# A change to a kernel

A Trainium2 kernel in raw Bass. Each change is traced through the code before it is run; then its result is given, and at the end why.

## The inputs

From the reference program:

~~~python
D_MODEL = 1024
BATCH = 1
SEQ = 256
DEPTH = 2
HEAD_DIM = 64
NSA_HEADS = 4
DIFF_HEADS = 4
FOX_HEADS = 8
NSA_WIDTH = NSA_HEADS * HEAD_DIM
DIFF_WIDTH = DIFF_HEADS * HEAD_DIM
FOX_WIDTH = FOX_HEADS * HEAD_DIM
MIX_WIDTH = NSA_WIDTH + DIFF_WIDTH + FOX_WIDTH
NSA_KV_HEADS = 1
NSA_GROUP = NSA_HEADS // NSA_KV_HEADS
NSA_BRANCHES = 3
CMP_BLOCK = 32
CMP_STRIDE = 16
CMP_HIDDEN = 256
SLC_BLOCK = 64
SLC_TOPK = 16
WINDOW = 512
DIFF_QK_DIM = HEAD_DIM // 2
DIFF_V_DIM = HEAD_DIM
D_FF = 2752
PLE_DIM = 256
ROPE_THETA = 10000.0
QUERY_BLOCK = 128
SLC_QUERY_BLOCK = 32
LN_EPS = 1e-5
NEG_BIG = -1e30
DEEPNORM_ALPHA = (2.0 * DEPTH) ** 0.25
DEEPNORM_BETA = (8.0 * DEPTH) ** -0.25
IN_SPLITS = (
    NSA_WIDTH,
    6 * NSA_KV_HEADS * HEAD_DIM,
    NSA_BRANCHES * NSA_HEADS,
    2 * DIFF_HEADS * DIFF_QK_DIM,
    2 * DIFF_HEADS * DIFF_QK_DIM,
    DIFF_HEADS * DIFF_V_DIM,
    FOX_WIDTH, FOX_WIDTH, FOX_WIDTH,
    FOX_HEADS,
)
IN_COLS = sum(IN_SPLITS)
N_MOD = 9
def setup_inputs(seed=0):
    out = dict(first_inputs(seed))
    for name, value in second_inputs(seed + 1).items():
        if name != "x":
            out[name + "_2"] = value
    return out
def setup_inputs(seed=0):
    import zlib
    import numpy as np
    out = dict(_drawn_inputs(seed))
    spreads = {}
    factors = {'fox_b_f': 51.448,
     'nsa_pos_k': 200.0,
     'nsa_pos_v': 200.0,
     'nsa_phi_k1': 28.798,
     'nsa_phi_k2': 28.361,
     'diff_lambda': 5.678,
     'diff_subln_g': 176.418,
     'ple_b_gate': 22.853,
     'conv_pw1_b_2': 8.0,
     'conv_dw_b_2': 6.09,
     'conv_ln_g_2': 3.005,
     'conv_ln_b_2': 8.0,
     'conv_pw2_b_2': 5.129,
     'attn_sink_2': 8.0,
     'nsa_phi_v1': 3.256,
     'nsa_phi_v2': 2.95}
    for name, (base, spread) in spreads.items():
        noise = np.random.default_rng([zlib.crc32(name.encode()), seed]).standard_normal(out[name].shape)
        drawn = base * np.exp(spread * noise) if base else spread * noise
        out[name] = __import__('jax').numpy.asarray(drawn.astype(out[name].dtype))
    for name, factor in factors.items():
        out[name] = (out[name] * factor).astype(out[name].dtype)
    return out
~~~

## The kernel

This version passes the check below. Parts that the changes do not touch are left out, as marked.

~~~python
import math
from contextlib import ExitStack
import numpy as np
import concourse.bass as bass
from concourse import mybir
P = 128
D = 1024
KT = D // P
S = 256
ST = S // P
DEPTH = 2
FF = 2816
FT = FF // P
Q = 512
RING = 11
STEPS = 11
LOOPS = FT // STEPS
AHEAD = 8
GROUPS = 18
NEG = -1e30
ALPHA = (2.0 * DEPTH) ** 0.25
CMP_BLOCK, CMP_STRIDE = 32, 16
NC = (S - CMP_BLOCK) // CMP_STRIDE + 1
HID = 256
# ... lines 25 to 31 stand in the diff
CONV_BATCHES = (4, 4, 4, 6)
PAD = (TAPS - 1) // 2
NMOD = 9
PITCH = 32
# ... lines 36 to 39 left out
AX = mybir.AxisListType
(T_CMP, T_KSLC, T_KWIN, T_FORGET, T_NQ, T_DQ, T_DK, T_FQ, T_FK) = (0, 1, 2, 3, 4, 6, 8, 10, 14)
PROJ_SCALE = [1.0, 1.0, 64 ** -0.5, 32 ** -0.5, 1.0, 64 ** -0.5, 64 ** -0.5, 1.0, 1.0]
V_SLC, V_WIN, V_DIFF, V_FOX, V_ALL = 0, 64, 128, 384, 896
# ... lines 44 to 61 left out
    def put(name, a, rows=slice(0, P)):
# ... lines 63 to 91 left out
    seen = (ends[None, None, :] <= np.arange(S).reshape(ST, P).T[:, :, None])
# ... lines 93 to 122 left out
def stream():
# ... lines 124 to 157 left out
    for l in range(DEPTH):
# ... lines 159 to 161 left out
        if l == 0:
            halves = [(t, a) for t in range(KT) for a in range(2)]
            for at, (t, a) in enumerate(halves):
                if not CONV_FILLS[t][a] or not any(CONV_FILLS[m][b] for m, b in halves[:at]):
                    yield ("up_half", ("conv", 0), (t, a), 2, False)
                if CONV_FILLS[t][a]:
# ... lines 168 to 171 left out
                    first = 2 if at + 1 < len(halves) else 0
# ... lines 173 to 191 left out
    before = kinds.index("conv")
# ... lines 193 to 197 left out
def lay_weights(inp):
    def matrix(key):
        kind, l = key
        if kind == "w_in":
# ... lines 202 to 205 left out
            last = np.zeros((D, P), np.float32)
# ... lines 207 to 211 left out
        if kind == "w_out":
            return inp["w_out"][l]
        if kind == "ple":
            return inp["ple_w_gate"][l]
# ... lines 216 to 222 stand in the diff
        q = w[:, :D].reshape(D, 2, 2, 4, 64).transpose(0, 1, 3, 2, 4).reshape(D, D)
        return np.concatenate([w[:, D:D + 256], q], axis=1)
    def gate_up(key):
        kind, l = key
        if kind in ("ffn1", "ffn2"):
            out = []
            for n in ("gate", "up"):
                w = np.zeros((D, FF), np.float32)
# ... lines 231 to 246 left out
    total = sum(n for *_, n, _ in items)
# ... lines 248 to 301 left out
class Seen:
    def __init__(self):
        self.at = {}
    def __call__(self, sem, n=1):
        self.at[sem.name] = self.at.get(sem.name, 0) + n
        return self.at[sem.name]
    def now(self, sem):
        return self.at.get(sem.name, 0)
def build(nc, weights, consts, norms, x_in, tokens_in, ctx_in, out, n_quarters):
    place, width = columns()
    RAW = raw_quarters()
    BATCHES = fill_batches()
# ... lines 314 to 323 left out
    with ExitStack() as stack:
        def sb(name, shape, dt=F32):
            return stack.enter_context(nc.sbuf_tensor(name, shape, dt))
        def sem(name):
            return stack.enter_context(nc.semaphore(name))
        ps = stack.enter_context(nc.psum_tensor("ps", [P, 8, 512], F32))
# ... lines 330 to 332 left out
        hidden = sb("hidden", [P, FT, 512])
        h_split = sb("h_split", [P, 2, 2, 512])
        x = sb("x", [P, KT, 512])
        zh = sb("zh", [P, KT, 512])
        zl = sb("zl", [P, KT, 512])
# ... lines 338 to 355 left out
        ident_r = sb("ident_r", [P, P])
        low_r = sb("low_r", [P, P])
        high_r = sb("high_r", [P, P])
# ... lines 359 to 361 left out
        lam_t = sb("lam_t", [P, 64])
        lam_s = sb("lam_s", [P, 4])
        subg = sb("subg", [P, 64])
        neg_max = sb("neg_max", [P, 32, 2])
# ... lines 366 to 371 stand in the diff
        mean_var = sb("mean_var", [P, ST, 2])
        root = sb("root", [P, ST])
        unit = sb("unit", [P, ST, 2])
# ... lines 375 to 378 left out
        def carve(start, *shape):
            return carve_of(hidden[:].rearrange("p a b -> p (a b)"), start, *shape)
        proj = carve(0, 10, S)
        val = carve(4608, ST, V_ALL)
        probs = carve(6400, 3, 512)
        probs_t = carve(7936, 2, 512)
        heads = carve(8960, ST, D)
        forget = carve(11008, S)[0:8]
        norm_gb = carve(8960, 2, 4, S)
        fl = carve(6400, 4, S)[0:8]
        hid_r = carve(7424, S)[0:2 * NC]
        pc_t = carve(7680, ST, P)
        phi_s = carve(7680, HID)
# ... lines 392 to 394 left out
        conv_in = carve(0, KT, 2, S + 2 * PAD)
        conv_out = carve(KT * 2 * (S + 2 * PAD), KT, 512)
        side = carve(KT * 2 * (S + 2 * PAD) + KT * 512, 4, 512)
        side_before = [sum(SIDES[:n]) for n in range(KT)]
# ... lines 399 to 404 stand in the diff
            return (zl if low else zh)[:, 2 * n:2 * n + 2, S:512] if n < 2 else h_split[:, low, n - 2, :].rearrange("p (a s) -> p a s", a=2)
        def k_split(n, low):
            return (zl if low else zh)[:, 4 + 2 * n:6 + 2 * n, S:512]
        def c(name, rows=slice(0, P)):
            s, w = place[name]
            return cst[rows, s:s + w]
        def r(ap):
            return ap.bitcast(F32R)
# ... lines 413 to 447 left out
        in_ready = sem("in_ready")
        sig_ready = sem("sig_ready")
        res_ready = sem("res_ready")
        dve_step = sem("dve_step")
# ... lines 452 to 454 left out
        proj_ready = sem("proj_ready")
# ... lines 456 to 460 left out
        swapped = sem("swapped")
        rope_ready = sem("rope_ready")
# ... lines 463 to 479 left out
        qk_low = sem("qk_low")
# ... lines 481 to 491 left out
        score_ready = sem("score_ready")
        max_ready = sem("max_ready")
        exp_done = sem("exp_done")
# ... lines 495 to 500 stand in the diff
        rms_act = sem("rms_act")
        heads_whole = sem("heads_whole")
        heads_turned = sem("heads_turned")
        heads_ready = sem("heads_ready")
# ... lines 505 to 549 left out
        def y_tile(T, d):
            return ps[:, d, :] if T == 512 else ps[:, 4 + d // 2, d % 2 * S:d % 2 * S + S]
        def tokens(t, first=0, n=4):
# ... lines 553 to 579 left out
        def score_bank(j):
            return (0, 1, 2, 7)[j % 4]
        def flat(z):
            return z[:].rearrange("p a b -> p (a b)")
        def mixer_jobs():
            jobs = []
            for t in range(ST):
                for i in range(4):
                    maps = [(T_DQ + n, T_DK + n, 32 * i, 32, V_DIFF + 64 * (2 * n + i // 2), None) for n in range(2)]
                    jobs.append((t, maps, "diff0" if i % 2 == 0 else "diff1", 256 + 64 * (i // 2)))
                for kind, kt, vc in (("slc", T_KSLC, V_SLC), ("win", T_KWIN, V_WIN)):
                    for i in range(2):
                        maps = [(T_NQ + n, kt, 64 * i, 64, vc, None) for n in range(2)]
                        jobs.append((t, maps, kind, 64 * i))
                for m in range(2):
                    for i in range(2):
                        maps = [(T_FQ + 2 * m + n, T_FK + 2 * m + n, 64 * i, 64, V_FOX + 64 * (4 * m + 2 * n + i),
                                 4 * m + 2 * n + i) for n in range(2)]
# ... lines 598 to 604 stand in the diff
                sp.dma_start(raw[:, n, :], source).then_inc(landed[n], 16)
            def slot_free(q, lap=None):
                before = q - RING
                if before in AMID:
# ... lines 609 to 639 left out
        class PE:
# ... lines 641 to 656 left out
                            m = nc.tensor.transpose(ps[:, 4 + n, t * S + i * P:t * S + i * P + P], x[:, 2 * n + i, t * P:t * P + P], c("ident"))
# ... lines 658 to 660 left out
            def mm(self, out, lhsT, rhs, first, last, **kw):
                return nc.tensor.matmul(out, lhsT, rhs, start=first, stop=last, **kw)
# ... lines 663 to 698 left out
            def tile(self, o, T, lap=None, coming=None):
                self.group([(o, True)], T, lap, coming)
# ... lines 701 to 807 left out
            def turn_rows(self, bank):
                if self.turns == self.fills:
                    return
                if self.turns:
                    self.pe.wait_ge(cols_taken, self.turns)
                self.turns += 1
                self.pe.wait_ge(rows_taken, self.turns)
                n = 2 * BATCHES[self.turns - 1]
                for i in range(4):
                    m = self.mm(ps[:, bank, n * i:n * i + n], row_buf[:, i * P:i * P + P], c("row_sel")[:, 0:n], True, True)
                m.then_inc(rows_turned, 1)
# ... lines 819 to 876 left out
                    return nc.tensor.transpose(ps[:, 4 + k // 2, at:at + P], tokens_block(t, k), c("ident"))
# ... lines 878 to 932 left out
            def mixer(self, l):
# ... lines 934 to 953 left out
                def swap(t, name, bank):
                    self.mm(ps[:, bank, :], c(name), proj[:, t:t + 2, :], True, True).then_inc(swapped, 1)
# ... lines 956 to 990 left out
                    m = nc.tensor.transpose(ps[:, 6, 2 * NC * h:2 * NC * h + 2 * NC], hid_r[:, h * P:h * P + P], c("ident", slice(0, 2 * NC))[:, 0:2 * NC])
# ... lines 992 to 1029 left out
                    m = nc.tensor.transpose(ps[:, 7, t * P:t * P + P], sc[:, t, :, :].rearrange("p a b -> p (a b)"), c("ident"))
# ... lines 1031 to 1039 left out
                pe.wait_ge(qk_low, lo0 + 7)
                if l == 0:
                    pe.wait_ge(masks_ready, 3)
                def scores(first):
                    if first == 2:
                        pe.wait_ge(cmp_taken, l + 1)
                        pe.wait_ge(qk_low, seen(qk_low, 8))
                    pair = (first, first + 1)
# ... lines 1048 to 1050 left out
                    for m in range(2):
                        for n, (a, b) in enumerate(((high_at, high_at), (low_at, high_at), (high_at, low_at))):
                            for j in pair:
                                qt, kt, p0, wd, _, _ = JOBS[j][1][m]
                                rows = slice(p0, p0 + wd)
                                self.mm(ps[:, score_bank(j), m * S:m * S + kw], r(a(qt)[rows, 0, own]), r(b(kt)[rows, 0, 0:kw]),
                                        m == 0 and n == 0, False, skip_group_check=True)
                    for j in pair:
                        for m in range(2):
                            p0, wd, _, fh = JOBS[j][1][m][2:]
                            rows = slice(p0, p0 + wd)
                            if fh is not None:
                                self.mm(ps[:, score_bank(j), m * S:m * S + kw], r(pick_r[rows, fh:fh + 1].broadcast_to([64, P])), r(forget_r[rows, 0:kw]),
                                        False, False, skip_group_check=True)
                    for j in pair:
                        both = ps[:, score_bank(j), :].rearrange("p (m k) -> p m k", m=2)[:, :, t * P:kw]
                        self.mm(both, r(ident_r[:]), r(low_r[:].unsqueeze(1).broadcast_to([P, 2, P])), False, True,
                                skip_group_check=True).then_inc(score_ready, 1)
                def blocks(j):
                    t, maps, _, _ = JOBS[j]
                    return [(m, kb, m * S + kb * P, v) for m, (_, _, _, _, v, _) in enumerate(maps) for kb in range(t + 1)]
                self.jobs(len(JOBS), 2, scores, blocks, lambda j, kb, v: val[:, kb, v:v + 64], lambda j: JOBS[j][0] + 1)
                pe.wait_ge(out_taken, seen.now(out_taken))
                self.stream(10)
                self.fill(7, 4)
                self.turn_heads()
                self.fills_out()
                self.rows_product(KT, lambda k: (zh[:, k, 0:S], zl[:, k, 0:S]), lambda k: None)
            def values(self, o, rows):
                for a in range(4):
                    h, lo = self.quarter()
                    for t in rows:
                        for i in range(2):
                            k = 2 * a + i
                            at = 256 * (t - rows[0])
# ... lines 1086 to 1092 stand in the diff
                    if j < n and j % 2 == 0:
                        if j >= 4:
                            pe.wait_ge(exp_done, e0 + maps * (j - 2))
                        scores(j)
                    if 2 <= j <= n + 1:
                        a = j - 2
                        pe.wait_ge(exp_done, e0 + maps * (a + 1))
                        if a >= 2:
                            pe.wait_ge(probs_t_ready, p0 + a - 1)
                        for i, (m, kb, at, v) in enumerate(blocks(a)):
                            o = nc.tensor.transpose(ps[:, 3 + a % 2, i * P:i * P + P], probs[:, a % 3, at:at + P], c("ident"))
                        o.then_inc(turned, 1)
                    if j >= 3:
                        a = j - 3
# ... lines 1107 to 1118 stand in the diff
            def turn_heads(self):
                pe, seen = self.pe, self.seen
                pe.wait_ge(heads_whole, seen(heads_whole))
                for t in range(ST):
                    for b in range(2):
                        for i in range(4):
                            o = nc.tensor.transpose(ps[:, 2 * t + b, i * P:i * P + P], heads[:, t, (4 * b + i) * P:(4 * b + i) * P + P], c("ident"))
                        o.then_inc(heads_turned, 1)
                pe.wait_ge(in_ready, seen(in_ready, 4))
            def square_product(self, T, coming=None):
                for d in range(KT):
                    self.tile(y_tile(T, d), T, coming=coming if d == 0 else None)
            def residual(self, T, g):
                pass
            def conv(self):
                pe, seen = self.pe, self.seen
                coming = self.coming_input(512)
                for n in range(KT):
                    for a in range(2):
                        if n >= 2 and a == 0:
                            pe.wait_ge(conv_taken, seen.now(conv_taken) + n - 1)
# ... lines 1140 to 1158 left out
                coming = self.coming_input(S)
# ... lines 1160 to 1163 left out
            def attention(self):
                pe, seen = self.pe, self.seen
                i0 = seen.now(in_ready)
                p0, r0 = seen.now(proj_ready), seen.now(rope_ready)
                seen(in_ready, 2 * KT)
                def swap(n):
                    pe.wait_ge(proj_ready, p0 + n + 3)
                    if n >= 2:
                        pe.wait_ge(rope_ready, r0 + n)
                    self.mm(ps[:, 5 - n % 2, :], c("swapax"), q_at[:, 2 * n:2 * n + 2, :], True, True).then_inc(swapped, 1)
# ... lines 1174 to 1176 left out
                for a in range(4):
                    h, lo = self.quarter()
                    for t in range(4):
                        for i in range(2):
                            k = 2 * a + i
                            m = self.mm3(ps[:, 6 + t // 2, 256 * (t % 2):256 * (t % 2) + 256], self.z(k, slice(t * P, t * P + P)),
                                         (h[:, i * 256:i * 256 + 256], lo[:, i * 256:i * 256 + 256]), k == 0 and t % 2 == 0, k == KT - 1,
                                         skip_group_check=True)
                    self.done(m)
                    if a == 0:
                        pe.wait_ge(proj_ready, p0 + 2)
                        self.mm(ps[:, 4, :], c("swapax"), k_at[:, :, 0:S], True, True).then_inc(swapped, 1)
                self.fills_out()
                for n in range(KT):
                    self.tile(ps[:, n // 2, n % 2 * S:n % 2 * S + S], S)
                    if n in (2, 4, 6):
                        if n == 4:
                            pe.wait_ge(rope_ready, r0 + 1)
                        swap(n // 2 - 1)
                seen(proj_ready, 6), seen(rope_ready, 5), seen(qk_low, 6), seen(val_ready, 1)
                l0 = seen.now(qk_low) - 6
                assert self.turns == self.fills
                def late_fill(a):
                    f, part, half = a // 4, a // 2 % 2, a % 2
                    if f > LATE_FILLS:
                        return
                    for i in range(4):
                        k = 4 * part + i
                        at = self.q + KT * f + k
                        assert RAW[at]
                        pe.wait_ge(landed[at % RING], 16 * (at // RING + 1))
                        m = self.mm(ps[32 * i:32 * i + 32, 6, 256 * half:256 * half + 256], cs[:, k, 10 - 2 * f:42 - 2 * f], raw[:, at % RING, 256 * half:256 * half + 256],
# ... lines 1209 to 1245 stand in the diff
        @block.tensor
        def _(pe):
            stages(PE(pe))
        class Act:
# ... lines 1250 to 1258 left out
            def f(self, out, in_, func, **kw):
                return nc.scalar.activation(out, in_, func, **kw)
            def start(self):
                self.act.wait_ge(x_landed, 16)
            def high(self, lap=None):
# ... lines 1264 to 1275 left out
                self.f(r(high[:, q % RING, :]), raw[:, q % RING, :], ACT.Copy).then_inc(high_ready, 1)
# ... lines 1277 to 1283 left out
            def split_x(self, T):
                if self.q:
                    self.ahead()
                for k in range(KT):
                    if self.q and k % 2 == 0:
                        self.act.wait_ge(res_ready, self.seen(res_ready))
                    self.f(r(zh[:, k, 0:T]), x[:, k, 0:T], ACT.Copy).then_inc(norm_ready, 1)
                self.seen(in_ready, KT * T // S)
                if self.q:
                    for n in range(4):
                        self.act.wait_ge(tokens_turned, n + 1)
                        self.f(x[:, n:KT:4, S:512], y_bank(n), ACT.Copy).then_inc(tokens_copied, 1)
                if not self.q:
# ... lines 1297 to 1300 left out
                    for dst, src in ((ident_r, "ident"), (low_r, "low"), (high_r, "high")):
                        self.f(r(dst[:]), c(src), ACT.Copy).then_inc(masks_ready, 1)
                    self.f(cs[:, :, 10:12], c("csil").rearrange("p (k c) -> p k c", k=KT), ACT.Silu).then_inc(cs_ready, 1)
            def ffn(self, T, rms=False):
                act, seen = self.act, self.seen
                h0 = seen(hidden_ready, RING if seen.now(hidden_ready) == 0 else 0)
                self.ahead()
                self.take_rows()
                s0, n0, q0 = self.s, self.n, self.q
# ... lines 1310 to 1330 left out
            def take_rows(self):
                if self.taken == self.fills:
                    return
                self.act.wait_ge(quarter_done, self.rows_at + RING)
                if self.taken:
                    self.act.wait_ge(rows_turned, self.taken)
                self.taken += 1
                self.f(row_buf[:], self.rows, ACT.Copy).then_inc(rows_taken, 1)
# ... lines 1339 to 1485 left out
                def exps(j, b):
                    t, maps, _, _ = JOBS[j]
                    for m in range(2):
                        self.f(probs[:, b, m * S:m * S + (t + 1) * P], ps[:, score_bank(j), m * S:m * S + (t + 1) * P], ACT.Exp,
                               bias=neg_max[:, j, m:m + 1], accum_out=sums[:, j, m:m + 1]).then_inc(exp_done, 1)
# ... lines 1491 to 1502 left out
            def jobs(self, n, exps):
                act, seen = self.act, self.seen
                m0, t0 = seen.now(max_ready), seen.now(turned)
                for j in range(n):
                    act.wait_ge(max_ready, m0 + j + 1)
                    if j >= 3:
                        act.wait_ge(turned, t0 + j - 2)
                    exps(j, j % 3)
                seen(max_ready, n), seen(turned, n)
            def turn_heads(self):
                act, seen = self.act, self.seen
                for t in range(ST):
                    for b in range(2):
                        act.wait_ge(heads_turned, seen(heads_turned))
                        self.f(r(zh[:, 4 * b:4 * b + 4, t * P:t * P + P]), ps[:, 2 * t + b, :].rearrange("p (k q) -> p k q", k=4),
                               ACT.Copy).then_inc(heads_ready, 1)
                seen(in_ready, 2 * ST)
# ... lines 1520 to 1531 left out
            def conv(self):
# ... lines 1533 to 1579 left out
                for k in range(KT):
                    act.wait_ge(scaled_ready, seen(scaled_ready))
                    self.f(conv_out[:, k, :], conv_out[:, k, :], ACT.Silu, bias=c("conv_ln_b")[:, k:k + 1]).then_inc(act_step, 1)
                    act.wait_ge(act_step, seen(act_step))
                    self.f(r(zh[:, k, :]), conv_out[:, k, :], ACT.Copy).then_inc(norm_ready, 1)
                seen(in_ready, KT)
                self.by_tile = True
            def attention(self):
# ... lines 1588 to 1591 left out
                def high_of(n):
                    act.wait_ge(rope_ready, seen(rope_ready))
                    self.f(r(q_pair(n, 0)), q_at[:, 2 * n:2 * n + 2, :], ACT.Copy).then_inc(qk_high, 1)
                through(4)
                for d in range(2):
                    self.f(k_at[:, d, :], ps[:, d, :], ACT.Copy).then_inc(proj_ready, 1)
                self.ahead()
                through(4)
                for i in range(2):
                    ins = self.f(v_at[:, 2 * i:2 * i + 2, :], ps[:, 6 + i, :], ACT.Copy)
                ins.then_inc(val_ready, 1)
                act.wait_ge(rope_ready, seen(rope_ready))
                for d in range(2):
                    self.f(r(k_split(d, 0)), k_at[:, d, :].rearrange("p (a s) -> p a s", a=2), ACT.Copy).then_inc(qk_high, 1)
                self.ahead()
                for n in range(4):
                    through(4)
                    self.f(q_at[:, 2 * n:2 * n + 2, :], ps[:, n, :], ACT.Copy, scale=64 ** -0.5).then_inc(proj_ready, 1)
# ... lines 1610 to 1628 stand in the diff
                self.root_first()
                for k in range(KT):
                    act.wait_ge(res_ready, seen(res_ready))
# ... lines 1632 to 1637 left out
        class Dve:
# ... lines 1639 to 1657 left out
            def link(self, ins):
                self.steps += 1
                ins.then_inc(dve_step, 1)
                self.dve.wait_ge(dve_step, self.steps)
            def low(self, lap=None):
# ... lines 1663 to 1668 left out
                self.tt(r(low[:, q % RING, :]), raw[:, q % RING, :], high[:, q % RING, :], ALU.subtract).then_inc(low_ready, 1)
# ... lines 1670 to 1676 left out
            def tt(self, out, a, b, op):
                return nc.vector.tensor_tensor(out, a, b, op)
            def stt(self, out, a, s, b, op0, op1):
                return nc.vector.scalar_tensor_tensor(out, a, s, b, op0, op1)
            def ts(self, out, a, s1, s2, op0, op1=None):
                return nc.vector.tensor_scalar(out, a, s1, s2, op0, op1) if op1 is not None else nc.vector.tensor_scalar(out, a, s1, None, op0)
# ... lines 1683 to 1881 left out
            def rotate(self, x2, bank, name):
                cos, sin = (c(f"{name}_{n}").unsqueeze(1).broadcast_to([P, 2, S]) for n in ("cos", "sin"))
                v, seen = self.dve, self.seen
                v.wait_ge(swapped, seen(swapped))
                t = tmp[:, 0, :].rearrange("p (a s) -> p a s", a=2)
                self.tt(t, ps[:, bank, :].rearrange("p (a s) -> p a s", a=2), sin, ALU.mult)
                self.link(self.tt(x2, x2, cos, ALU.mult))
                self.tt(x2, x2, t, ALU.add).then_inc(rope_ready, 1)
                v.wait_ge(rope_ready, seen(rope_ready))
# ... lines 1891 to 1997 left out
                def maxima(j, b):
                    t = JOBS[j][0]
                    nc.vector.tensor_reduce(neg_max[:, j, :], ps[:, score_bank(j), :].rearrange("p (m k) -> p m k", m=2)[:, :, 0:(t + 1) * P],
                                            AX.X, ALU.max, negate=True).then_inc(max_ready, 1)
                def take(j, b):
                    t, maps, kind, at = JOBS[j]
                    self.link(nc.vector.reciprocal(coef[:, j, :], sums[:, j, :]))
                    if kind in ("slc", "win"):
                        h = at // 64
                        self.link(self.tt(coef[:, j, :], coef[:, j, :], g[:, t, h:4:2, 1 if kind == "slc" else 2], ALU.mult))
                    if kind == "diff1":
                        self.link(self.ts(coef[:, j, :], coef[:, j, :], lam_s[:, 2:3], None, ALU.mult))
                    one = heads[:, t, at:at + 64]
                    dst = bass.AP(one.tensor, one.offset, [list(one.ap[0]), [P, 2], [1, 64]])
                    src = ps[:, 5 + b, 0:2 * P].rearrange("p (m d) -> p m d", m=2)[:, :, 0:64]
                    cf = coef[:, j, :].unsqueeze(2).broadcast_to([P, 2, 64])
                    v.wait_ge(out_ready, seen(out_ready))
                    if kind in ("fox", "diff0"):
                        self.tt(dst, src, cf, ALU.mult).then_inc(out_taken, 1)
                    else:
                        half = tmp[:, 0, 0:P].rearrange("p (m d) -> p m d", m=2)
                        self.tt(half, src, cf, ALU.mult).then_inc(out_taken, 1)
                        v.wait_ge(out_taken, self.taken0 + j + 1)
                        self.link(self.tt(dst, dst, half, ALU.add))
                def copy(j, b):
                    n = 2 * (JOBS[j][0] + 1) * P
                    nc.vector.tensor_copy(probs_t[:, b, 0:n], ps[:, 3 + b, 0:n]).then_inc(probs_t_ready, 1)
# ... lines 2025 to 2043 left out
            def turn_heads(self):
                v, seen = self.dve, self.seen
                for t in range(ST):
                    for b in range(2):
                        v.wait_ge(heads_ready, seen(heads_ready))
                        rows = slice(t * P, t * P + P)
                        self.tt(r(zl[:, 4 * b:4 * b + 4, rows]), ps[:, 2 * t + b, :].rearrange("p (k q) -> p k q", k=4),
                                zh[:, 4 * b:4 * b + 4, rows], ALU.subtract).then_inc(in_ready, 1)
            def last_product(self):
                self.by_tile, self.paired = True, False
            def jobs(self, n, maxima, copy, take):
                v, seen = self.dve, self.seen
                s0, t0 = seen.now(score_ready), seen.now(turned)
                self.taken0 = seen.now(out_taken)
                for j in range(n + 3):
                    if j < n:
                        v.wait_ge(score_ready, s0 + j + 1)
                        maxima(j, j % 3)
                    if 2 <= j <= n + 1:
                        v.wait_ge(turned, t0 + j - 1)
                        copy(j - 2, (j - 2) % 2)
                    if j >= 3:
                        take(j - 3, (j - 3) % 2)
                v.wait_ge(out_taken, seen(out_taken, n))
                seen(score_ready, n), seen(turned, n)
# ... lines 2069 to 2077 left out
            def conv(self):
# ... lines 2079 to 2136 left out
                for k in range(0, KT, 2):
                    self.tt(conv_out[:, k:k + 2, :], conv_out[:, k:k + 2, :], ps[:, 0, :].unsqueeze(1).broadcast_to([P, 2, 512]), ALU.subtract).then_inc(dev_ready, 1)
# ... lines 2139 to 2143 left out
                for m in range(KT + 1):
                    if m < KT:
                        self.stt(in_halves(conv_out[:, m, :]), in_halves(conv_out[:, m, :]), c("conv_ln_g")[:, m:m + 1], rstd, ALU.mult, ALU.mult).then_inc(scaled_ready, 1)
                    if m >= 1:
                        k = m - 1
                        v.wait_ge(norm_ready, seen(norm_ready))
                        self.tt(r(zl[:, k, :]), conv_out[:, k, :], zh[:, k, :], ALU.subtract).then_inc(in_ready, 1)
# ... lines 2151 to 2156 left out
            def attention(self):
# ... lines 2158 to 2161 left out
                def low_of(n):
                    v.wait_ge(qk_high, seen(qk_high))
                    self.tt(r(q_pair(n, 1)), q_at[:, 2 * n:2 * n + 2, :], q_pair(n, 0), ALU.subtract).then_inc(qk_low, 1)
# ... lines 2165 to 2167 left out
                self.rotate(k_at[:, :, 0:S], 4, "ax")
                through(4)
                self.ahead()
                for d in range(2):
                    v.wait_ge(qk_high, seen(qk_high))
                    self.tt(r(k_split(d, 1)), k_at[:, d, :].rearrange("p (a s) -> p a s", a=2), k_split(d, 0), ALU.subtract).then_inc(qk_low, 1)
                for n in range(4):
                    through(4)
# ... lines 2176 to 2206 stand in the diff
            def finish(self):
                v, seen = self.dve, self.seen
                self.recip_of(S)
                v.wait_ge(rstd_ready, seen(rstd_ready, 4))
                for k in range(KT):
                    i = self.stt(in_halves(wide[:, k, 0:S]), in_halves(x[:, k, 0:S]), c("final_g")[:, k:k + 1], ps[:, 4:6, 0:S // 2], ALU.mult, ALU.mult)
# ... lines 2213 to 2218 left out
        def _(pool):
# ... lines 2220 to 2227 left out
            def low_of(n, i):
                split(starts[4 * n + i])
            def split(q):
                pool.wait_ge(high_ready, sum(not a for a in RAW[:q + 1]))
                nc.gpsimd.tensor_tensor(r(low[:, q % RING, :]), raw[:, q % RING, :], high[:, q % RING, :], ALU.subtract).then_inc(low_ready, 1)
            def sum_squares(T, before, norms_before):
                for k in range(1, SUMMED):
# ... lines 2235 to 2237 left out
                    nc.gpsimd.tensor_tensor(square[:, 0, 0:T], square[:, 0, 0:T], square[:, k, 0:T], ALU.add).then_inc(power_summed, 1)
            for m in range(2 * DEPTH):
# ... lines 2240 to 2242 left out
                for t in range(ST):
                    nc.gpsimd.tensor_tensor(tokens(t), tokens(t), norm_gb[:, 0], ALU.mult).then_inc(pool_step, 1)
# ... lines 2245 to 2248 left out
            pool.wait_ge(shifted, KT * 3 * DEPTH)
# ... lines 2250 to 2284 left out
    inp = {k: np.asarray(v) for k, v in inputs.items()}
# ... lines 2286 to 2302 left out
~~~

## The check

Each version is built for the chip and then run in the instruction-level simulator with its race detector on. The run must end, and the outputs must be finite and agree with the reference within bounds. A version can fail by a data race, a semaphore race, a deadlock, NaN or inf, wrong values, a read of memory that it has not written, or a refusal by the build. The simulator fills memory that was never written with NaN and refuses most reads of bytes that still belong to an earlier tile.

## Change 1, to the kernel above

~~~diff
--- before.py
+++ after.py
@@ -25,7 +25,7 @@
 TAPS = 31
 SIDES = (0, 7, 9, 9, 9, 9, 9, 13)
 LATE_FILLS = 3
-LATE_FROM = 22
+LATE_FROM = 10
 SUMMED = 6
 CONV_FILLS = ((0, 0), (0, 1), (1, 1), (1, 1), (1, 1), (1, 1), (1, 1), (1, 1))
 TAIL_FILLS = 5
@@ -216,7 +216,7 @@
         if kind == "pw2":
             return inp["conv_pw2_w_2"][0]
         if kind == "wo":
-            return inp["attn_w_o_2"][0]
+            return inp["attn_w_o_2"][0].reshape(2, 2, 4, 64, D).transpose(0, 2, 1, 3, 4).reshape(D, D)
         w = inp["attn_w_qkv_2"][0]
         if kind == "v":
             return w[:, D + 256:D + 512]
@@ -366,6 +366,7 @@
         sums = sb("sums", [P, 32, 2])
         coef = sb("coef", [P, 32, 2])
         sink_e = sb("sink_e", [P, 32])
+        sink_n = sb("sink_n", [P, 16])
         spare = sb("spare", [P, 1])
         rms = sb("rms", [P, 8])
         moments = sb("moments", [P, ST, 2, 6])
@@ -399,6 +400,10 @@
         q_at = carve(0, KT, S)
         k_at = carve(2048, 2, 512)
         v_at = carve(3072, 4, 256)
+        probs_at = carve(4096, 4, 512)
+        probs_t_at = carve(6144, 4, 512)
+        out_at = carve(8192, 2, S)
+        inverse = carve(8704, S)
         def q_split(n, low):
             return (zl if low else zh)[:, n, S:512] if n < 4 else h_split[:, low, (n - 4) // 2, (n - 4) % 2 * S:(n - 4) % 2 * S + S]
         def q_pair(n, low):
@@ -495,6 +500,8 @@
         sink_ready = sem("sink_ready")
         turned = sem("turned")
         probs_t_ready = sem("probs_t_ready")
+        probs_t_copied = sem("probs_t_copied")
+        sums_taken = sem("sums_taken")
         out_ready = sem("out_ready")
         out_taken = sem("out_taken")
         rms_in = sem("rms_in")
@@ -598,7 +605,7 @@
                         jobs.append((t, maps, "fox", 512 + 64 * (4 * m + i)))
             return jobs
         JOBS = mixer_jobs()
-        JOBS2 = [(t, p, g, i) for t in range(ST) for p in range(2) for g in range(4) for i in range(2)]
+        PAIRS = [(p, g, t) for p in range(2) for g in range(4) for t in range(ST)]
         @block.sync
         def _(sp):
             def load(n, source):
@@ -1086,7 +1093,7 @@
                             m = self.mm3(o[:, at:at + 256], self.z(k, slice(t * P, t * P + P)), (h[:, i * 256:i * 256 + 256], lo[:, i * 256:i * 256 + 256]),
                                          k == 0 and at == 0, k == KT - 1, skip_group_check=True)
                     self.done(m)
-            def jobs(self, n, maps, scores, blocks, v_of, kbs, beside=None):
+            def jobs(self, n, maps, scores, blocks, v_of, kbs):
                 pe, seen = self.pe, self.seen
                 e0, p0, o0 = seen.now(exp_done), seen.now(probs_t_ready), seen.now(out_taken)
                 for j in range(n + 3):
@@ -1107,12 +1114,8 @@
                         pe.wait_ge(probs_t_ready, p0 + a + 1)
                         if a >= 2:
                             pe.wait_ge(out_taken, o0 + a - 1)
-                        if beside:
-                            beside(a)
-                            if a >= 1:
-                                pe.wait_ge(out_taken, o0 + a)
                         for i, (m, kb, at, v) in enumerate(blocks(a)):
-                            o = self.mm(ps[:, 5 if beside else 5 + a % 2, m * P:m * P + P], probs_t[:, a % 2, i * P:i * P + P],
+                            o = self.mm(ps[:, 5 + a % 2, m * P:m * P + P], probs_t[:, a % 2, i * P:i * P + P],
                                         v_of(a, kb, v).unsqueeze(1).broadcast_to([P, 2, 64]), kb == 0, kb == kbs(a) - 1)
                         o.then_inc(out_ready, 1)
                 seen(exp_done, maps * n), seen(probs_t_ready, n), seen(out_taken, n)
@@ -1209,37 +1212,69 @@
                                     a == 0, f == LATE_FILLS and part == 1, skip_group_check=True)
                         if half:
                             m.then_inc(quarter_done, 1)
-                def scores(first):
-                    pair = (first, first + 1)
-                    if first == 0:
-                        pe.wait_ge(qk_low, l0 + 4)
+                def scores(n):
+                    p, g, t = PAIRS[n]
+                    if n == 0:
                         pe.wait_ge(val_ready, seen.now(val_ready))
-                    if first == 2:
-                        swap(3)
-                        pe.wait_ge(rope_ready, r0 + 5)
-                    if first == 8:
-                        pe.wait_ge(qk_low, l0 + 6)
-                    for n in range(3):
-                        for j in pair:
-                            t, p, g, i = JOBS2[j]
+                    if n % 4 == 0:
+                        pe.wait_ge(qk_low, l0 + 3 + n // 4)
+                    if n >= 2:
+                        pe.wait_ge(exp_done, e0 + 2 * (n - 1))
+                    for m in range(3):
+                        for i in range(2):
                             rows = slice(64 * i, 64 * i + 64)
-                            self.mm(ps[:, score_bank(j), :], r(q_split(4 * p + g, n == 1)[rows, t * P:t * P + P]), r(k_split(p, n == 2)[rows]),
-                                    n == 0, False, skip_group_check=True)
-                    for j in pair:
-                        t = JOBS2[j][0]
-                        self.mm(ps[:, score_bank(j), P:2 * P] if t == 0 else ps[:, score_bank(j), 0:P], r(ident_r[:]), r((low_r if t == 0 else high_r)[:]),
+                            self.mm(ps[:, score_bank(2 * n + i), :], r(q_split(4 * p + g, m == 1)[rows, t * P:t * P + P]), r(k_split(p, m == 2)[rows]),
+                                    m == 0, False, skip_group_check=True)
+                    for i in range(2):
+                        bank = score_bank(2 * n + i)
+                        self.mm(ps[:, bank, P:2 * P] if t == 0 else ps[:, bank, 0:P], r(ident_r[:]), r((low_r if t == 0 else high_r)[:]),
                                 False, True, skip_group_check=True).then_inc(score_ready, 1)
-                def v_of(j, kb, v):
-                    t, p, g, i = JOBS2[j]
-                    return v_at[:, kb, 64 * (2 * p + i):64 * (2 * p + i) + 64]
-                self.jobs(len(JOBS2), 1, scores, lambda j: [(0, kb, kb * P, None) for kb in range(4)], v_of, lambda j: 4, late_fill)
+                def turn_probs(n):
+                    for i in range(2):
+                        pe.wait_ge(exp_done, e0 + 2 * n + i + 1)
+                        if n:
+                            pe.wait_ge(probs_t_copied if i else probs_t_ready, n if i else t0 + n)
+                        for kb in range(4):
+                            m = nc.tensor.transpose(ps[:, 3 + i, kb * P:kb * P + P], probs_at[:, 2 * (n % 2) + i, kb * P:kb * P + P], c("ident"))
+                        m.then_inc(turned, 1)
+                def outputs(n):
+                    p, g, t = PAIRS[n]
+                    pe.wait_ge(sums_taken, n + 1)
+                    if t == 0 and n:
+                        pe.wait_ge(out_taken, o0 + n // 2)
+                    for i in range(2):
+                        self.mm(ps[64 * i:64 * i + 64, 5, S + t * P:S + t * P + P], coef[:, 2 * n + i, 1:2].broadcast_to([P, 64]), c("ident"),
+                                t == 0, False, skip_group_check=True)
+                    pe.wait_ge(probs_t_ready, t0 + n + 1)
+                    pe.wait_ge(probs_t_copied, n + 1)
+                    for kb in range(4):
+                        for i in range(2):
+                            v = 64 * (2 * p + i)
+                            m = self.mm(ps[64 * i:64 * i + 64, 5, t * P:t * P + P], v_at[:, kb, v:v + 64],
+                                        probs_t_at[:, 2 * (n % 2) + i, kb * P:kb * P + P], False, kb == 3, skip_group_check=True)
+                    if t == ST - 1:
+                        m.then_inc(out_ready, 1)
+                e0, t0, o0, i1 = seen.now(exp_done), seen.now(probs_t_ready), seen.now(out_taken), seen.now(in_ready)
+                for n in range(len(PAIRS) + 2):
+                    if n < len(PAIRS):
+                        scores(n)
+                    if n == 0:
+                        pe.wait_ge(proj_ready, p0 + 6)
+                        self.mm(ps[:, 6, :], c("swapax"), q_at[:, 6:8, :], True, True).then_inc(swapped, 1)
+                    if 1 <= n <= len(PAIRS):
+                        turn_probs(n - 1)
+                    if n >= 2:
+                        if n == 2:
+                            pe.wait_ge(rope_ready, r0 + 5)
+                        late_fill(2 * n - 4)
+                        late_fill(2 * n - 3)
+                        outputs(n - 2)
                 self.q += KT * (LATE_FILLS + 1)
                 self.fills += 1
-                self.turn_heads()
+                self.turn_rows(3)
+                seen(in_ready, KT)
                 for d in range(KT):
-                    self.tile(y_tile(S, d), S)
-                    if d == 1:
-                        self.turn_rows(3)
+                    self.tile(y_tile(S, d), S, coming=[i1 + k + 1 for k in range(KT)] if d == 0 else None)
             def finish(self):
                 self.summed_power(S)
                 self.spread(S, 4)
@@ -1610,19 +1645,39 @@
                     self.ahead()
                     if n:
                         high_of(n - 1)
-                high_of(3)
                 for _ in range(LATE_FILLS + 1):
                     self.fill(6, 3)
-                def exps(j, b):
-                    self.f(probs[:, b, :], ps[:, score_bank(j), :], ACT.Exp, bias=neg_max[:, j, 0:1], accum_out=sums[:, j, 0:1]).then_inc(exp_done, 1)
-                    t, p, g, i = JOBS2[j]
-                    h = 4 * (2 * p + i) + g
-                    self.f(sink_e[:, j:j + 1], c("sink")[:, h:h + 1], ACT.Exp, bias=neg_max[:, j, 0:1]).then_inc(sink_ready, 1)
-                    if LATE_FROM <= j < LATE_FROM + AHEAD:
+                m0, t0, o0 = seen.now(max_ready), seen.now(turned), DEPTH * len(JOBS)
+                def exps(n):
+                    p, g, t = PAIRS[n]
+                    act.wait_ge(max_ready, m0 + n + 1)
+                    if n >= 2:
+                        act.wait_ge(turned, t0 + 2 * n - 2)
+                    for i in range(2):
+                        j = 2 * n + i
+                        self.f(probs_at[:, 2 * (n % 2) + i, :], ps[:, score_bank(j), :], ACT.Exp, bias=neg_max[:, j, 0:1],
+                               accum_out=sums[:, j, 0:1]).then_inc(exp_done, 1)
+                    for i in range(2):
+                        j, h = 2 * n + i, 4 * (2 * p + i) + g
+                        self.f(sink_e[:, j:j + 1], c("sink")[:, h:h + 1], ACT.Exp, bias=neg_max[:, j, 0:1]).then_inc(sink_ready, 1)
+                def copy(n):
+                    act.wait_ge(turned, t0 + 2 * n + 2)
+                    self.f(probs_t_at[:, 2 * (n % 2) + 1, :], ps[:, 4, :], ACT.Copy).then_inc(probs_t_copied, 1)
+                for n in range(len(PAIRS) + 3):
+                    if 1 <= n <= len(PAIRS):
+                        copy(n - 1)
+                    if n < len(PAIRS):
+                        exps(n)
+                    if n == 0:
+                        high_of(3)
+                    if n >= 3 and n % 2 == 0 or n == len(PAIRS) + 2:
+                        act.wait_ge(out_taken, o0 + (n - 3) // 2 + 1)
+                        self.f(r(zh[:, (n - 3) // 2, 0:S]), out_at[:, (n - 3) // 2 % 2, :], ACT.Copy).then_inc(heads_ready, 1)
+                    if LATE_FROM <= n < LATE_FROM + AHEAD:
                         self.next_high()
-                self.jobs(len(JOBS2), exps)
-                self.turn_heads()
-                self.take_rows()
+                    if n == len(PAIRS):
+                        self.take_rows()
+                seen(max_ready, len(PAIRS)), seen(turned, 2 * len(PAIRS)), seen(in_ready, KT)
                 self.by_tile = True
             def finish(self):
                 act, seen = self.act, self.seen
@@ -2176,31 +2231,54 @@
                     self.ahead()
                     if n:
                         low_of(n - 1)
-                    self.rotate(q_at[:, 2 * n:2 * n + 2, :], 5 - n % 2, "ax")
-                low_of(3)
+                    if n < 3:
+                        self.rotate(q_at[:, 2 * n:2 * n + 2, :], 5 - n % 2, "ax")
                 for _ in range(LATE_FILLS + 1):
                     self.filled()
                 assert not any(RAW[self.q:self.q + AHEAD])
                 self.n += AHEAD
                 self.s = self.q + AHEAD
-                def maxima(j, b):
-                    t, p, g, i = JOBS2[j]
-                    h = 4 * (2 * p + i) + g
-                    self.link(nc.vector.tensor_reduce(coef[:, j, 0:1], ps[:, score_bank(j), :], AX.X, ALU.max))
-                    self.ts(neg_max[:, j, 0:1], coef[:, j, 0:1], c("sink")[:, h:h + 1], -1.0, ALU.max, ALU.mult).then_inc(max_ready, 1)
-                def copy(j, b):
-                    nc.vector.tensor_copy(probs_t[:, b, :], ps[:, 3 + b, :]).then_inc(probs_t_ready, 1)
-                def take(j, b):
-                    t, p, g, i = JOBS2[j]
-                    h = 4 * (2 * p + i) + g
-                    v.wait_ge(sink_ready, seen(sink_ready))
-                    self.link(self.tt(sums[:, j, 0:1], sums[:, j, 0:1], sink_e[:, j:j + 1], ALU.add))
-                    self.link(nc.vector.reciprocal(coef[:, j, 1:2], sums[:, j, 0:1]))
+                self.ts(sink_n[:], c("sink"), -1.0, None, ALU.mult)
+                s0, t0, h0 = seen.now(score_ready), seen.now(turned), seen.now(heads_ready)
+                def maxima(n):
+                    p, g, t = PAIRS[n]
+                    for i in range(2):
+                        j = 2 * n + i
+                        v.wait_ge(score_ready, s0 + j + 1)
+                        m = nc.vector.tensor_reduce(neg_max[:, j, 0:1], ps[:, score_bank(j), :], AX.X, ALU.max, negate=True)
+                    self.link(m)
+                    self.tt(neg_max[:, 2 * n:2 * n + 2, 0], neg_max[:, 2 * n:2 * n + 2, 0], sink_n[:, 8 * p + g:8 * p + g + 5:4], ALU.min).then_inc(max_ready, 1)
+                def copy(n):
+                    v.wait_ge(turned, t0 + 2 * n + 1)
+                    nc.vector.tensor_copy(probs_t_at[:, 2 * (n % 2), :], ps[:, 3, :]).then_inc(probs_t_ready, 1)
+                def total(n):
+                    both = sums[:, 2 * n:2 * n + 2, 0]
+                    v.wait_ge(sink_ready, 2 * n + 2)
+                    self.link(self.tt(both, both, sink_e[:, 2 * n:2 * n + 2], ALU.add))
+                    nc.vector.reciprocal(coef[:, 2 * n:2 * n + 2, 1], both).then_inc(sums_taken, 1)
+                def take(m):
                     v.wait_ge(out_ready, seen(out_ready))
-                    self.ts(heads[:, t, 64 * h:64 * h + 64], ps[:, 5, 0:64], coef[:, j, 1:2], None, ALU.mult).then_inc(out_taken, 1)
-                self.jobs(len(JOBS2), maxima, copy, take)
-                self.ts(rms[:, 0:1], coef[:, 0, 0:1], 1.0, None, ALU.mult).then_inc(heads_whole, 1)
-                self.turn_heads()
+                    self.link(nc.vector.tensor_copy(inverse, ps[:, 5, S:2 * S]))
+                    self.tt(out_at[:, m % 2, :], ps[:, 5, 0:S], inverse, ALU.mult).then_inc(out_taken, 1)
+                def low_out(m):
+                    v.wait_ge(heads_ready, h0 + m + 1)
+                    self.tt(r(zl[:, m, 0:S]), out_at[:, m % 2, :], zh[:, m, 0:S], ALU.subtract).then_inc(in_ready, 1)
+                for n in range(len(PAIRS) + 3):
+                    if n < len(PAIRS):
+                        maxima(n)
+                    if n == 0:
+                        self.rotate(q_at[:, 6:8, :], 6, "ax")
+                    if n >= 3 and n % 2 == 0 or n == len(PAIRS) + 2:
+                        take((n - 3) // 2)
+                    if 1 <= n <= len(PAIRS):
+                        copy(n - 1)
+                        total(n - 1)
+                    if n == 1:
+                        low_of(3)
+                    if n >= 4 and n % 2 == 1:
+                        low_out((n - 4) // 2)
+                low_out(KT - 1)
+                seen(score_ready, 2 * len(PAIRS)), seen(turned, 2 * len(PAIRS)), seen(heads_ready, KT)
                 v.wait_ge(low_ready, self.n)
                 self.take_cols(3)
                 self.last_product()
~~~

### Trace

1. Hunks in order.
   - `LATE_FROM` 22 → 10.
   - `wo` rows are permuted.
   - `sink_n` [P,16] is added.
   - New carves of `hidden`: `probs_at`, `probs_t_at`, `out_at`, `inverse`.
   - Semaphores `probs_t_copied` and `sums_taken` are added.
   - `JOBS2` becomes `PAIRS` (16 entries).
   - `jobs` loses `beside`.
   - PE attention: banks 0,1,2,7 scores, 3/4 transposes, 5 outputs and inverse sums, 6 last swap and late fills.
   - Act: `exps`, `copy`, the `zh` write and `take_rows` share one loop.
   - DVE: `maxima`, `copy`, `total`, `take`, `low_out`.

2. Carves. `hidden` holds 22*512 = 11264 words. `q_at` 0–2048, `k_at` to 3072, `v_at` to 4096, `probs_at` 4*512 to 6144, `probs_t_at` to 8192, `out_at` 2*256 to 8704, `inverse` to 8960. They are disjoint and end where `norm_gb` (8960) begins. `sink_n` adds 64 bytes per partition; the SBUF total cannot be formed from the printed lines.

3. Head order. `PAIRS[n]` has n = 8p+2g+t and output tile n//2 = 4p+g. Partition 64i+d holds head 8p+4i+g. `reshape(2, 2, 4, 64, D).transpose(0, 2, 1, 3, 4)` puts that head at row 128(4p+g)+64i+d, which matches. `sink_n[:, 8 * p + g:8 * p + g + 5:4]` gives 8p+g and 8p+g+4, the right pair; the last slice, 11:16:4, stays within 16. min(-max, -sink) equals the old -max(max, sink).

4. First trips on PE.
   - `scores(0)` waits `qk_low` l0+3: two k lows and `low_of(0)`. Act's `high_of(0)` follows its copies of banks 0 and 1, so those banks are free.
   - `scores(1)` takes banks 2 and 7. Is bank 2 still being read by Act's q copy? The line before, `pe.wait_ge(proj_ready, p0 + 6)`, covers 2 k copies and 4 q copies. Bank 7 held v; `val_ready` was awaited.
   - n = 4, 8, 12 wait l0+4, 5, 6 for tiles from 2, 4, 6: pairs 1, 2, 3. `low_of(3)` is issued at DVE n=1.

5. Bank 6 and the last swap. It is written at n=0 after v left, and read by `rotate(..., 6, "ax")` after `maxima(0)`. `late_fill(0)` comes at n=2 behind `pe.wait_ge(rope_ready, r0 + 5)`: one k and four q rotations. Bank 5, read by `rotate` 2, is covered by the same wait. Bank 4 was read by `rotate` 1 ahead of `maxima(0)` on DVE; `turn_probs(0)` waits an exp that waits that maximum. No collision appears here.

6. Slot reuse.
   - `scores(n)` waits `e0 + 2 * (n - 1)`: pairs through n-2 exponentiated, which covers the earlier users of banks `score_bank(2 * n)` and `score_bank(2 * n + 1)`.
   - `exps(n)` writes `probs_at` slot n%2 after `t0 + 2 * n - 2`, both transposes of pair n-2.
   - Bank 3 waits `t0 + n` on `probs_t_ready`; bank 4 waits n on `probs_t_copied`.
   - `probs_t_at` slot n%2 was read by `outputs(n-2)`, with no explicit wait. Is that unordered? `copy(n)` waits `turned` from `turn_probs(n)`, in PE trip n+1, while `outputs(n-2)` was in trip n. The Trainium skill's TensorE page says matmuls start and complete in program order, so the increment covers that read.

7. Accumulation in bank 5. At t=0, `coef[...].broadcast_to([P, 64])` against `c("ident")` puts the inverse of query q in column S+q, with start true on partitions 64i..64i+63. Does that clear live data? By the Trainium skill's PSUM page, start clears the bits of the whole bank in those quadrants only, so i=0 and i=1 do not touch each other. The value matmuls then use start false at columns t*P: kb=0 overwrites, kb=1..3 add. At t=1 columns S+128 and 128 still have clear bits from t=0, so they overwrite too. The next clear, at n=2, waits `o0 + n // 2` = o0+1, which `take(0)` supplies on its second read of the bank; its first read was linked. The columns hold finished sums.

8. `sums` and `coef`. `total(n)` waits `sink_ready` 2n+2, posted after both exps on Act; ScalarE is strict FIFO. The addition is linked, the reciprocal posts `sums_taken`, and `outputs` waits n+1. `sink_n` is written without a link, but two reductions and `self.link(m)` stand before its first read, so DVE order and the semaphore cover it. Here a DVE instruction never takes two PSUM inputs: `take` copies the inverse to SBUF first.

9. Deadlock, middle trip 4. PE: `scores(4)` needs exp of pair 2; `turn_probs(3)` needs exp 3; `outputs(2)` needs `take(0)`. DVE: `maxima(4)` needs `scores(4)`, already ahead on PE; `take(0)` needs `outputs(1)` from PE trip 3, which needs `copy(1)`, `total(1)` from DVE trip 2 and Act `copy(1)` from Act trip 2. Act: `copy(3)`, `exps(4)`, then `out_taken` o0+1, given by DVE in trip 4 before anything that Act owes it. `low_out(0)` at DVE trip 5 finds `heads_ready` posted. No cycle.

10. Last trips. Takes fall at n=4,6,...,18 with index 0..7; low outs at 5,...,17 with 0..6, then `low_out(KT - 1)`. `out_at` slot m%2 is rewritten at trip 2m+4, after `low_out(m-2)` already awaited Act's read. Late fills: 2n-4 and 2n-3 reach a=15 at n=9. Act's `next_high` runs at n=10..17, eight times; `exps(10)` already implies `scores(10)`, behind all late fills on PE. The waits inside `next_high` are left out, but the slots it needs were freed by then.

11. Tail. `turn_rows(3)` writes bank 3 after `outputs(15)` awaited `probs_t_ready` t0+16, and bank 6 was read before `rows_taken`. The output tiles start in bank 4, freed by `probs_t_copied` 16. Bank 5 begins at d=2, after d=0 consumed all eight `in_ready`, so after `take(7)`. `seen(in_ready, KT)` on PE and Act matches eight increments. The form that `coming` expects is in omitted lines.

12. Act's `o0 = DEPTH * len(JOBS)` is 2*24 = 48; each mixer's DVE `take` posts 24. PE uses `seen.now(out_taken)`. They agree if both mixers precede attention; the stage order is left out. PE does not advance `exp_done` or `out_taken` afterwards, which matters only if another job loop follows. With `DEPTH` named in the expression, attention after the second mixer is the reading that fits, but no printed line confirms it.

13. Weighing. No printed line yields a fault. The riskiest new access is the shared bank 5 with its bit clear at t=0, closed by `pe.wait_ge(out_taken, o0 + n // 2)`. The residue is in omitted lines: `coming` and the stage order. The forecast is that the version passes.

Verdict before the run: it passes the check (chance of passing: 82 in 100).

### Result

The version passed the check. It also gave the right result on a Trainium2 chip.

## Why change 1 passed

A near version failed with a data race:

~~~text
RaceCondition: Single-core race (core 0)
READ(hidden) without proper synchronization with prior op WRITE(hidden) which is DVE instruction #2612, but this READ is only synchronized with DVE instructions through #2610.
Prior Instruction I-29612 : DVE TensorTensor wait:S[dve_step]>=386 out=[dt.float32@hidden_set+8192:[[11264, 128], [1, 256]]] in=[dt.float32@ps_set+2560:[[4096, 128], [1, 256]], dt.float32@hidden_set+8704:[[11264, 128], [1, 256]]] op=AluOpType.mult  update:S[out_taken]++1
[cut]
~~~

From that version to this one:

~~~diff
--- before.py
+++ after.py
@@ -1648,5 +1648,5 @@
                 for _ in range(LATE_FILLS + 1):
                     self.fill(6, 3)
-                m0, t0, o0 = seen.now(max_ready), seen.now(turned), seen.now(out_taken)
+                m0, t0, o0 = seen.now(max_ready), seen.now(turned), DEPTH * len(JOBS)
                 def exps(n):
                     p, g, t = PAIRS[n]
@@ -1678,5 +1678,5 @@
                     if n == len(PAIRS):
                         self.take_rows()
-                seen(max_ready, len(PAIRS)), seen(turned, 2 * len(PAIRS)), seen(out_taken, KT), seen(in_ready, KT)
+                seen(max_ready, len(PAIRS)), seen(turned, 2 * len(PAIRS)), seen(in_ready, KT)
                 self.by_tile = True
             def finish(self):
~~~

The sharpest risk is Act's read of `out_at` before DVE has written it. DVE's `take` ends with `.then_inc(out_taken, 1)`, and Act waits `o0 + (n - 3) // 2 + 1` before copying `out_at` to `zh`. `out_taken` is not fresh: `mixer_jobs` makes 12 jobs per t, 24 in all, each posting it once per layer, so the count is 48 if both mixers precede attention. The stage list is left out, but the passing run fits it.

`o0 = DEPTH * len(JOBS)` is 2*24 = 48, so the waits are 49 to 56. The near version used Act's `seen.now(out_taken)`. The printed Act `jobs` never counts that semaphore, so its value there was likely 0; waits of 1 to 8 would already be met by the mixers' increments.

The message fits. The write is DVE's multiply, out at `hidden_set+8192` (`out_at` slot 0), in from `ps_set+2560` (bank 5) and `hidden_set+8704` (`inverse`), with an `out_taken` update. The unnamed READ, likely Act's `ACT.Copy`, was ordered only through #2610. The rule, from code and message: a semaphore that earlier stages raised needs the engine's baseline to count those increments.

Bank 5 reuse is also held, by `pe.wait_ge(out_taken, o0 + n // 2)`, where PE's `jobs` does count `out_taken`.

The trace in hindsight. The forecast was right. Step 12 decided it: it recounts 24 jobs and 48 increments for Act's `o0` and compares them with PE's `seen.now(out_taken)`. It does not say that Act's own counter omits the mixers, the fault in the near version. Step 13 ranked bank 5 as riskiest and left this baseline among the residue. Recounted and correct: carves ending at 8960, takes at trips 4 to 18, low outs at 5 to 17 plus one, late fills to 15 at trip 9, eight `next_high` calls. Steps 10, 11 and 12 rested partly on left-out lines (`next_high`, the row reads and `coming`, the stage order). The pass settles those doubts for the simulator run, and the reported right result supports it on the chip.

To carry over. When an engine starts waiting on a semaphore that earlier stages already raised, check that its starting count includes those increments; a per-engine counter omits them if that engine never counted the semaphore.
